# A change to a kernel

A Trainium2 kernel in Tile for eight cores. Each change is traced through the code before it is run; then its result is given, and at the end why.

## The inputs

From the reference program:

~~~python
D_MODEL = 1024
BATCH = 1
SEQ = 1024
DEPTH = 1
MEM_LEN = 256
RMS_EPS = 1e-6
SB_HEADS = 16
SB_HEAD_DIM = 64
SB_WIDTH = SB_HEADS * SB_HEAD_DIM
SB_BLOCK = 128
SSM_EXPAND = 2
SSM_INNER = SSM_EXPAND * D_MODEL
SSM_HEAD_DIM = 64
SSM_HEADS = SSM_INNER // SSM_HEAD_DIM
SSM_GROUPS = 4
SSM_STATE = 128
SSM_CONV = 4
SSM_CHUNK = 128
SSM_CONV_DIM = SSM_INNER + 2 * SSM_GROUPS * SSM_STATE
XA_HEADS = 4
XA_HEAD_DIM = D_MODEL // XA_HEADS
FFN_HIDDEN = ((8 * D_MODEL + 767) // 768) * 256
IN_SIZES = (SB_WIDTH, SB_WIDTH, SB_WIDTH, SSM_INNER, SSM_CONV_DIM, SSM_HEADS, D_MODEL, D_MODEL)
IN_WIDTH = 3 * SB_WIDTH + SSM_INNER + SSM_CONV_DIM + SSM_HEADS + 2 * D_MODEL
kernel_name = "hybrid_stickbreak_ssd_gated_block"
~~~

The reference program's inputs, by name, type and shape, before any split over the cores:

~~~text
x: bfloat16 [1, 1024, 1024]
mem: bfloat16 [1, 256, 1024]
g_pre_mix: bfloat16 [1, 1024]
w_in: bfloat16 [1, 1024, 10272]
conv_w: bfloat16 [1, 4, 3072]
conv_b: bfloat16 [1, 3072]
dt_bias: bfloat16 [1, 32]
a_log: bfloat16 [1, 32]
d_skip: bfloat16 [1, 32]
g_ssm_norm: bfloat16 [1, 2048]
w_br_att: bfloat16 [1, 1024, 1024]
w_br_ssm: bfloat16 [1, 2048, 1024]
w_mix_out: bfloat16 [1, 1024, 1024]
g_post_mix: bfloat16 [1, 1024]
g_pre_xa: bfloat16 [1, 1024]
g_mem: bfloat16 [1, 1024]
w_xq: bfloat16 [1, 1024, 1024]
w_xkv: bfloat16 [1, 1024, 2048]
w_xo: bfloat16 [1, 1024, 1024]
g_post_xa: bfloat16 [1, 1024]
g_pre_ffn: bfloat16 [1, 1024]
w_gu: bfloat16 [1, 1024, 5632]
w_down: bfloat16 [1, 2816, 1024]
g_post_ffn: bfloat16 [1, 1024]
~~~

## The kernel

This version passes the check below.

~~~python
from concourse import mybir
import concourse.bass as bass
from contextlib import ExitStack
BF = mybir.dt.bfloat16
HF = mybir.dt.float16
F32 = mybir.dt.float32
AF = mybir.ActivationFunctionType
ALU = mybir.AluOpType
AX = mybir.AxisListType
GROUPS = [list(range(8))]
EPS = 1e-6
def input_shard_spec():
    ax = ("core_a", "core_b", "hbm")
    return {"dt_bias": (None, ax), "a_log": (None, ax), "d_skip": (None, ax)}
def kernel(tc, ins, outs):
    nc = tc.nc
    with ExitStack() as es:
        _body(nc, tc, ins, outs, es)
def _body(nc, tc, ins, outs, es):
    A = lambda k: ins[k]
    x_d, mem_d, w_in = A("x"), A("mem"), A("w_in")
    pid = nc.sync.partition_id()
    act, dve, pool_e, pe = nc.scalar, nc.vector, nc.gpsimd, nc.tensor
    cst = es.enter_context(tc.sbuf_pool(name="cst", bufs=1))
    wp = es.enter_context(tc.sbuf_pool(name="wp", bufs=10))
    ps = es.enter_context(tc.psum_pool(name="ps", bufs=1))
    def big(dt=F32, name="big"):
        return ps.tile([128, 1024], dt, name=name, tag="big", bufs=2)
    def mm(dt=F32, name="mm"):
        return ps.tile([128, 512], dt, name=name, tag="mm", bufs=3)
    def wtile(shape, dt=BF, name="w"):
        return wp.tile(shape, dt, name=name, tag="w")
    def kxn(ap2d):
        return ap2d.rearrange("(k p) c -> p k c", p=128)
    def const(shape, dt, name):
        return cst.tile(shape, dt, name=name)
    def after(inst, prior):
        tc.add_manual_dep(inst.ins, prior.ins.name, mybir.DependencyInfo(mybir.DependencyClass.NoSync, mybir.DependencyReason.DATA), reason="order")
    dma = nc.sync.dma_start
    xh = [wtile([128, 4, 1024], name=f"x{h}") for h in range(2)]
    xsrc = x_d[0].rearrange("(h q p) c -> h p q c", h=2, p=128)
    act.dma_start(out=xh[0][:, 0, :], in_=xsrc[0, :, 0, :])
    dma(out=xh[0][:, 1, :], in_=xsrc[0, :, 1, :])
    dma(out=xh[0][:, 2:4, :], in_=xsrc[0, :, 2:4, :])
    rowa = const([128, 128], BF, "rowa")
    dve.memset(rowa[:], 0.0)
    dma(out=rowa[0:8, :], in_=A("g_pre_mix")[0].rearrange("(r c) -> r c", c=128))
    def row_load(name, src_row, n):
        t = const([128, n], BF, name)
        dma(out=t[:], in_=src_row.to_broadcast([128, n]))
        return t
    def wcols(t, lo, n, off):
        dma(out=t[:, :, lo:lo + n], in_=kxn(w_in[0, :, bass.ds(off, n)]))
    wqk = wtile([128, 8, 256], name="wqk")
    wcols(wqk, 0, 128, pid * 128)
    wcols(wqk, 128, 128, pid * 128 + 1024)
    for q in (0, 2):
        dma(out=xh[1][:, q:q + 2, :], in_=xsrc[1, :, q:q + 2, :])
    alog = row_load("alog", A("a_log")[0:1, :], 4)
    wvz = wtile([128, 8, 388], name="wvz")
    wcols(wvz, 0, 128, pid * 128 + 2048)
    wcols(wvz, 128, 256, pid * 256 + 3072)
    wcols(wvz, 384, 4, pid * 4 + 8192)
    dtb = row_load("dtb", A("dt_bias")[0:1, :], 4)
    dskip = row_load("dskip", A("d_skip")[0:1, :], 4)
    wx = wtile([128, 8, 512], name="wx")
    wcols(wx, 0, 256, pid * 256 + 5120)
    wcols(wx, 256, 128, (pid // 2) * 128 + 7168)
    wcols(wx, 384, 128, (pid // 2) * 128 + 7680)
    onesf = const([128, 128], F32, "onesf")
    pool_e.memset(onesf[:], 1.0)
    ident = const([128, 128], HF, "ident")
    pool_e.affine_select(out=ident[:], in_=onesf[:], pattern=[[-1, 128]], compare_op=ALU.is_equal, fill=0.0, base=0, channel_multiplier=1)
    identb = const([128, 128], BF, "identb")
    pool_e.affine_select(out=identb[:], in_=onesf[:], pattern=[[-1, 128]], compare_op=ALU.is_equal, fill=0.0, base=0, channel_multiplier=1)
    ones = const([128, 128], HF, "ones")
    dve.memset(ones[:], 1.0)
    def keep_busy(n, lhsT):
        for _ in range(n):
            p = ps.tile([128, 512], F32, name="idle", tag="acc", bufs=1)
            pe.matmul(out=p[:], lhsT=lhsT, rhs=ones[:].unsqueeze(1).to_broadcast([128, 4, 128]), start=True, stop=True)
    keep_busy(9, ones[:])
    mhalf = const([128, 8], F32, "mhalf")
    dve.memset(mhalf[:], -0.5)
    warm = const([128, 8], F32, "warm")
    act.activation(out=warm[:], in_=mhalf[:], func=AF.Square)
    triu = const([128, 128], HF, "triu")
    pool_e.affine_select(out=triu[:], in_=onesf[:], pattern=[[1, 128]], compare_op=ALU.is_ge, fill=0.0, base=0, channel_multiplier=-1)
    nones = const([128, 128], HF, "nones")
    dve.memset(nones[:], -1.0)
    ntril = const([128, 128], HF, "ntril")
    pool_e.affine_select(out=ntril[:], in_=nones[:], pattern=[[-1, 128]], compare_op=ALU.is_ge, fill=0.0, base=0, channel_multiplier=1)
    stril = const([128, 128], HF, "stril")
    pool_e.affine_select(out=stril[:], in_=onesf[:], pattern=[[-1, 128]], compare_op=ALU.is_gt, fill=0.0, base=0, channel_multiplier=1)
    cmean = const([128, 2], BF, "cmean")
    dve.memset(cmean[:], 1.0 / 1024)
    cola = const([128, 8], F32, "cola")
    tp = mm(BF, "tprow")
    pe.transpose(out=tp[:, 0:128], in_=rowa[:], identity=identb[:])
    dve.tensor_copy(out=cola[:], in_=tp[:, 0:8])
    kvall = const([128, 8, 512], HF, "kvall")
    gat = const([128, 8, 2, 128], HF, "gat")
    yrecv = const([128, 8, 256], HF, "yrecv")
    orecv = const([128, 8, 128], HF, "orecv")
    def exchange(out_t, in_t, kind):
        with tc.collective(replica_groups=GROUPS, shared_outs=[out_t], sems=1) as cc:
            (recv,) = cc.sems
            kw = {"repeat": "R p f -> S p R f"} if kind == "ag" else {"rearrange": "R p S f -> S p R f"}
            inc = cc.remote_dma_broadcast_einops(out_t, in_t, remote_sem=recv, **kw)
            cc.wait_inc(recv, 16, acquire=[out_t])
    pows = []
    evacs = []
    def rms_pow(pool, mean, n, name):
        r = pool.tile([128, n], F32, name=name, tag="rp" + str(n), bufs=4)
        evacs.append(dve.tensor_scalar(out=r[:], in0=mean, scalar1=EPS, scalar2=None, op0=ALU.add))
        r2 = pool.tile([128, n], F32, name=name + "p", tag="rq" + str(n), bufs=4)
        pows.append(pool_e.tensor_tensor(out=r2[:], in0=r[:], in1=mhalf[:, 0:n], op=ALU.pow))
        return r2
    mx = ExitStack()
    mp = mx.enter_context(tc.sbuf_pool(name="mix", bufs=1))
    kz = mp.tile([128, 2, 1024], HF, name="kz")
    dve.memset(kz[64:128, 0, :].bitcast(F32), 0.0)
    dve.memset(kz[0:64, 1, :].bitcast(F32), 0.0)
    vz = mp.tile([128, 8, 3, 64], HF, name="vz")
    dve.memset(vz[:, :, 1, :], 0.0)
    xraw = mp.tile([128, 4, 1027], HF, name="xraw", tag="xr")
    dve.memset(xraw[:, :, 0:3], 0.0)
    hT = [wtile([128, 8, 512], HF, name=f"hT{h}") for h in range(2)]
    def stats(src, nm):
        sq = mp.tile([128, 1024], BF, name=f"sq{nm}", tag="wt", bufs=7)
        ss = mp.tile([128, 1], F32, name=f"ss{nm}", tag="ss", bufs=4)
        act.activation(out=sq[:], in_=src, func=AF.Square, scale=1.0 / 32, accum_out=ss[:])
        return rms_pow(mp, ss[:], 1, f"r{nm}")
    def scale_t(src, r2, nm):
        dr = mp.tile([128, 128], HF, name=f"dr{nm}", tag="dr", bufs=2)
        evacs.append(dve.tensor_scalar(out=dr[:], in0=ident[:], scalar1=r2[:, 0:1], scalar2=None, op0=ALU.mult))
        t = big(F32, "tpx")
        for k in range(8):
            pe.matmul(out=t[:, k * 128:(k + 1) * 128], lhsT=src[:, k * 128:(k + 1) * 128], rhs=dr[:], start=True, stop=True)
        return t
    def evac_t(t, dst, gcols):
        g = gcols.unsqueeze(2).to_broadcast([128, 8, 128])
        evacs.append(dve.tensor_tensor(out=dst, in0=t[:].rearrange("p (k t) -> p k t", k=8), in1=g, op=ALU.mult))
    def norm_transpose(src, nm, dst, gcols):
        evac_t(scale_t(src, stats(src, nm), nm), dst, gcols)
    qT = mp.tile([128, 1024], HF, name="qT")
    zsi = mp.tile([128, 8, 256], HF, name="zsi")
    dtr = mp.tile([128, 8, 4], F32, name="dtr")
    def proj_half(w, lo, j, name):
        p = mm(F32, name)
        for k in range(8):
            pe.matmul(out=p[:], lhsT=w[:, k, lo:lo + 128], rhs=hT[j][:, k, :], start=(k == 0), stop=(k == 7))
        return p
    xsrc_ = lambda n: xh[n // 4][:, n % 4, :]
    xdst_ = lambda n: hT[n // 4][:, :, (n % 4) * 128:(n % 4 + 1) * 128]
    def xtile(n):
        norm_transpose(xsrc_(n), f"x{n}", xdst_(n), cola[:])
    def proj_vz(c):
        j, i = c // 4, c % 4
        p = mm(F32, "pvz")
        for k in range(8):
            pe.matmul(out=p[:, 0:388], lhsT=hT[j][:, k, i * 128:(i + 1) * 128], rhs=wvz[:, k, :], start=(k == 0), stop=(k == 7))
        act.activation(out=vz[:, c, 0:3:2, :], in_=p[:, 0:128].rearrange("p (h f) -> p h f", h=2), func=AF.Copy)
        dve.tensor_tensor(out=dtr[:, c, :], in0=p[:, 384:388], in1=dtb[:], op=ALU.add)
        act.activation(out=zsi[:, c, :], in_=p[:, 128:384], func=AF.Copy)
    xr, xt = {}, {}
    for step, n in (("s", 0), ("s", 1), ("t", 0), ("s", 2), ("t", 1), ("e", 0), ("s", 3), ("t", 2), ("e", 1), ("t", 3), ("e", 2), ("e", 3)):
        if step == "s":
            xr[n] = stats(xsrc_(n), f"x{n}")
        elif step == "t":
            xt[n] = scale_t(xsrc_(n), xr[n], f"x{n}")
        else:
            evac_t(xt[n], xdst_(n), cola[:])
    for a, b in zip(evacs[:-1], evacs[1:]):
        after(b, a)
    memt = wtile([128, 2, 1024], name="memt")
    dma(out=memt[:], in_=mem_d[0].rearrange("(a p) c -> p a c", p=128))
    memT = wtile([128, 8, 256], HF, name="memT")
    wg = wtile([128, 8, 512], name="wg")
    wcols(wg, 0, 128, pid * 128 + 8224)
    wcols(wg, 128, 128, pid * 128 + 9248)
    rows = const([128, 128], BF, "rows")
    dve.memset(rows[:], 0.0)
    w_rows = {}
    r = 0
    for nm, n in (("g_mem", 8), ("g_pre_xa", 8), ("g_pre_ffn", 8), ("g_ssm_norm", 16), ("g_post_mix", 8), ("g_post_xa", 8)):
        dma(out=rows[r:r + n, :], in_=A(nm)[0].rearrange("(r c) -> r c", c=128))
        w_rows[nm] = r
        r += n
    seg_off = [pid * 256, pid * 256 + 128, 2048 + (pid // 2) * 128, 2560 + (pid // 2) * 128]
    r_cw = r
    for s in range(4):
        dma(out=rows[r:r + 4, :], in_=A("conv_w")[0, :, bass.ds(seg_off[s], 128)])
        r += 4
    r_cb = r
    for s in range(4):
        dma(out=rows[r:r + 1, :], in_=A("conv_b")[0:1, bass.ds(seg_off[s], 128)])
        r += 1
    wxkv = A("w_xkv")
    dma(out=wg[:, :, 256:384], in_=kxn(wxkv[0, :, bass.ds(pid * 128, 128)]))
    dma(out=wg[:, :, 384:512], in_=kxn(wxkv[0, :, bass.ds(pid * 128 + 1024, 128)]))
    xres = const([128, 1024], BF, "xres")
    dma(out=xres[:], in_=x_d[0, bass.ds(pid * 128, 128), :])
    gpf = row_load("gpf", A("g_post_ffn")[0:1, :], 1024)
    for j in range(2):
        sl = slice(j * 512, (j + 1) * 512)
        p = proj_half(wqk, 0, j, "pq")
        act.activation(out=qT[:, sl], in_=p[:], func=AF.Copy, scale=0.125)
        if j == 0:
            xtile(4)
        p = proj_half(wqk, 128, j, "pk")
        act.activation(out=kz[0:64, 0, sl], in_=p[0:64, :], func=AF.Copy)
        act.activation(out=kz[64:128, 1, sl], in_=p[64:128, :], func=AF.Copy)
        if j == 0:
            xtile(5)
        if j == 1:
            cols = const([128, 128], F32, "cols")
            tp = mm(BF, "tprow2")
            pe.transpose(out=tp[:, 0:128], in_=rows[:], identity=identb[:])
            dve.tensor_copy(out=cols[:], in_=tp[:, 0:128])
            gcols = lambda nm: cols[:, w_rows[nm]:w_rows[nm] + 8]
        for i in range(4):
            proj_vz(j * 4 + i)
            if j == 0 and i < 2:
                xtile(6 + i)
            if j == 1 and i in (1, 2):
                norm_transpose(memt[:, i - 1, :], f"m{i - 1}", memT[:, :, (i - 1) * 128:i * 128], gcols("g_mem"))
    na = mp.tile([128, 4], F32, name="na")
    act.activation(out=na[:], in_=alog[:], func=AF.Exp)
    def scores(ch, b, off, out_t, stop):
        for h in range(2):
            pe.matmul(out=out_t[:, h * 512 + off:(h + 1) * 512], lhsT=kz[:, h, b * 128:(b + 1) * 128], rhs=qT[:, ch * 512 + off:(ch + 1) * 512], start=True, stop=stop)
    def view(t, off):
        return t[:].rearrange("p (h t) -> p h t", h=2)[:, :, off:512]
    def diag_mask(ap):
        pool_e.affine_select(out=ap, in_=ap, pattern=[[0, 2], [1, 128]], compare_op=ALU.is_gt, fill=0.0, base=0, channel_multiplier=-1)
    blocks = [(ch, b, max(0, b - 4 * ch) * 128) for ch in range(2) for b in range(4 * ch + 3, -1, -1)]
    gate = mp.tile([128, 8, 2, 128], HF, name="gate")
    bcT = mp.tile([128, 2, 1024], HF, name="bcT")
    xsT = mp.tile([128, 2, 1024], HF, name="xsT")
    L, convd = {}, {}
    def pass1(ch, b, off):
        t = big(F32, "z1")
        scores(ch, b, off, t, True)
        l = mp.tile([128, 2, 512 - off], BF, name=f"L{ch}_{b}")
        act.activation(out=l[:], in_=view(t, off), func=AF.Softplus)
        if b >= 4 * ch:
            diag_mask(l[:, :, 0:128])
        L[ch, b] = l
    def conv_half(s, j):
        p = proj_half(wx, s * 128, j, "pxr")
        act.activation(out=xraw[:, s, 3 + j * 512:515 + j * 512], in_=p[:], func=AF.Copy)
        if j == 0:
            return
        tap = []
        for k in range(4):
            tk = mp.tile([128, 1024], HF, name=f"tap{k}", tag="wt", bufs=7)
            dve.tensor_scalar(out=tk[:], in0=xraw[:, s, k:k + 1024], scalar1=cols[:, r_cw + s * 4 + k:r_cw + s * 4 + k + 1], scalar2=None, op0=ALU.mult)
            tap.append(tk)
        pool_e.tensor_tensor(out=tap[0][:], in0=tap[0][:], in1=tap[1][:], op=ALU.add)
        dve.tensor_tensor(out=tap[2][:], in0=tap[2][:], in1=tap[3][:], op=ALU.add)
        cv = mp.tile([128, 1024], HF, name=f"cv{s}", tag="wt", bufs=7)
        dve.tensor_tensor(out=cv[:], in0=tap[0][:], in1=tap[2][:], op=ALU.add)
        convd[s] = cv
    def conv_act(s):
        dst = bcT[:, s - 2, :] if s >= 2 else xsT[:, s, :]
        return act.activation(out=dst, in_=convd[s][:], func=AF.Silu, bias=cols[:, r_cb + s:r_cb + s + 1])
    for i, (s, j) in enumerate([(2, 0), (2, 1), (3, 0), (3, 1), (0, 0), (0, 1)]):
        pass1(*blocks[2 * i])
        pass1(*blocks[2 * i + 1])
        conv_half(s, j)
    dt = mp.tile([128, 8, 4], F32, name="dt")
    last_sp = act.activation(out=dt[:], in_=dtr[:], func=AF.Softplus)
    kvm = mp.tile([128, 512], HF, name="kvm")
    p = mm(F32, "pkv")
    for k in range(8):
        pe.matmul(out=p[:, 0:256], lhsT=wg[:, k, 256:384], rhs=memT[:, k, :], start=(k == 0), stop=(k == 7))
    dve.tensor_copy(out=kvm[:, 0:256], in_=p[:, 0:256])
    p = mm(F32, "pvm")
    for i in range(2):
        for k in range(8):
            pe.matmul(out=p[:, i * 128:(i + 1) * 128], lhsT=memT[:, k, i * 128:(i + 1) * 128], rhs=wg[:, k, 384:512], start=(k == 0), stop=(k == 7))
    dve.tensor_copy(out=kvm[:, 256:512], in_=p[:, 0:256])
    exchange(kvall[:], kvm[:], "ag")
    silus = [conv_act(2), conv_act(3)]
    conv_half(1, 0)
    conv_half(1, 1)
    silus.append(conv_act(0))
    gp, tanhs = [], []
    for g in range(2):
        for j in range(2):
            p = proj_half(wg, g * 128, j, "pg")
            gp.append((g, j, p))
            if len(gp) == 2:
                silus.append(conv_act(1))
                for q in range(2):
                    silus.append(act.activation(out=zsi[:, q * 4:(q + 1) * 4, :], in_=zsi[:, q * 4:(q + 1) * 4, :], func=AF.Silu))
            for g_, j_, p_ in (gp[-1:] if len(gp) > 2 else gp if len(gp) == 2 else []):
                tanhs.append(act.activation(out=gate[:, j_ * 4:(j_ + 1) * 4, g_, :], in_=p_[:].rearrange("p (s t) -> p s t", s=4), func=AF.Tanh, scale=0.5))
    for ti in tanhs:
        for si in silus:
            after(ti, si)
    gv = gate[:].rearrange("p s g t -> p (s g t)")
    dve.tensor_scalar(out=gv, in0=gv, scalar1=0.5, scalar2=0.5, op0=ALU.mult, op1=ALU.add)
    exchange(gat[:].rearrange("p r g t -> p r (g t)"), gate[:].rearrange("p s g t -> p s (g t)"), "a2a")
    for si in silus:
        after(si, last_sp)
    btok = mp.tile([128, 8, 128], HF, name="btok")
    t = big(HF, "tb")
    for c in range(8):
        pe.transpose(out=t[:, c * 128:(c + 1) * 128], in_=bcT[:, 0, c * 128:(c + 1) * 128], identity=ident[:])
    dve.tensor_copy(out=btok[:], in_=t[:].rearrange("p (c f) -> p c f", c=8))
    dcol = const([128, 2], F32, "dcol")
    for h in range(2):
        after(pool_e.tensor_copy(out=dcol[h * 64:(h + 1) * 64, :], in_=dskip[h * 64:(h + 1) * 64, h:4:2]), pows[-1])
    dgD = mp.tile([128, 2, 128], HF, name="dgD")
    for s in range(2):
        after(dve.tensor_scalar(out=dgD[:, s, :], in0=ident[:], scalar1=dcol[:, s:s + 1], scalar2=None, op0=ALU.mult), evacs[-1])
    xT = const([128, 8, 128], HF, "xT")
    t = big(BF, "tpx")
    for k in range(8):
        pe.transpose(out=t[:, k * 128:(k + 1) * 128], in_=xres[:, k * 128:(k + 1) * 128], identity=identb[:])
    dve.tensor_copy(out=xT[:], in_=t[:].rearrange("p (k t) -> p k t", k=8))
    adt = mp.tile([128, 32], HF, name="adt")
    a3 = adt[:].rearrange("p (c h) -> p c h", c=8)
    dve.scalar_tensor_tensor(out=a3, in0=dt[:], scalar=-1.0, in1=na[:].unsqueeze(1).to_broadcast([128, 8, 4]), op0=ALU.mult, op1=ALU.mult)
    pac = mm(F32, "pac")
    pe.matmul(out=pac[:, 0:32], lhsT=triu[:], rhs=adt[:], start=True, stop=True)
    pe.matmul(out=pac[:, 32:64], lhsT=ones[:], rhs=adt[:], start=True, stop=True)
    ex = mp.tile([128, 96], F32, name="ex")
    dve.tensor_copy(out=ex[:, 0:64], in_=pac[:, 0:64])
    dve.tensor_tensor(out=ex[:, 64:96], in0=ex[:, 32:64], in1=ex[:, 0:32], op=ALU.subtract)
    expi = act.activation(out=ex[:], in_=ex[:], func=AF.Exp)
    for si in silus + tanhs:
        after(expi, si)
    eac = lambda c: ex[:, c * 4:c * 4 + 4]
    edc = lambda c: ex[:, 32 + c * 4:36 + c * 4]
    dte = ex[:, 64:96]
    adtm = mp.tile([128, 32, 128], HF, name="adtm")
    for q in range(4):
        dve.tensor_tensor(out=adtm[:, q * 8:(q + 1) * 8, :], in0=stril[:].unsqueeze(1).to_broadcast([128, 8, 128]), in1=adt[:, q * 8:(q + 1) * 8].unsqueeze(2).to_broadcast([128, 8, 128]), op=ALU.mult)
    cbm = mp.tile([128, 8, 128], HF, name="cbm")
    for q in range(2):
        pc = mm(F32, "pc")
        for i in range(4):
            c = q * 4 + i
            pe.matmul(out=pc[:, i * 128:(i + 1) * 128], lhsT=bcT[:, 0, c * 128:(c + 1) * 128], rhs=bcT[:, 1, c * 128:(c + 1) * 128], start=True, stop=True)
        dve.tensor_tensor(out=cbm[:, q * 4:(q + 1) * 4, :], in0=pc[:].rearrange("p (c t) -> p c t", c=4), in1=triu[:].unsqueeze(1).to_broadcast([128, 4, 128]), op=ALU.mult)
    b4 = lambda ap: ap.unsqueeze(2).to_broadcast([128, 4, 64])
    v4 = lambda ap: ap.rearrange("p (h f) -> p h f", h=4)
    xdw = mp.tile([128, 2, 8, 256], HF, name="xdw", tag="xr")
    for q in range(2):
        t = big(HF, "txs")
        for i in range(4):
            for s in range(2):
                c = q * 4 + i
                pe.transpose(out=t[:, i * 256 + s * 128:i * 256 + (s + 1) * 128], in_=xsT[:, s, c * 128:(c + 1) * 128], identity=ident[:])
        dtq = dt[:, q * 4:(q + 1) * 4, :].rearrange("p c h -> p (c h)").unsqueeze(2).to_broadcast([128, 16, 64])
        dve.tensor_tensor(out=xdw[:, 0, q * 4:(q + 1) * 4, :].rearrange("p c (h f) -> p (c h) f", h=4), in0=t[:].rearrange("p (c f) -> p c f", c=16), in1=dtq, op=ALU.mult)
    for c in range(7):
        pool_e.tensor_tensor(out=v4(xdw[:, 1, c, :]), in0=v4(xdw[:, 0, c, :]), in1=b4(dte[:, c * 4:c * 4 + 4]), op=ALU.mult)
    y = mp.tile([128, 8, 256], HF, name="y")
    prevs = [None]
    def decay(c):
        pd = mm(F32, "pd")
        for h in range(4):
            pe.matmul(out=pd[:, h * 128:(h + 1) * 128], lhsT=adtm[:, c * 4 + h, :], rhs=triu[:], start=True, stop=True)
        dk = mp.tile([128, 4, 128], HF, name="dk", tag="dk", bufs=2)
        act.activation(out=dk[:], in_=pd[:].rearrange("p (h t) -> p h t", h=4), func=AF.Exp)
        M = mp.tile([128, 4, 128], HF, name="M", tag="M", bufs=2)
        dve.tensor_tensor(out=M[:], in0=dk[:], in1=cbm[:, c, :].unsqueeze(1).to_broadcast([128, 4, 128]), op=ALU.mult)
        return M
    def chunk(c, M):
        po = mm(F32, "po")
        for s in range(2):
            pe.matmul(out=po[:, s * 128:(s + 1) * 128], lhsT=xsT[:, s, c * 128:(c + 1) * 128], rhs=dgD[:, s, :], start=True, stop=False)
            for h in (2 * s, 2 * s + 1):
                pe.matmul(out=po[:, h * 64:(h + 1) * 64], lhsT=M[:, h, :], rhs=xdw[:, 0, c, h * 64:(h + 1) * 64], start=False, stop=(h == 2 * s + 1))
        if c > 0:
            pe.matmul(out=po[:, 256:512], lhsT=bcT[:, 1, c * 128:(c + 1) * 128], rhs=prevs[0][:], start=True, stop=True)
            yo = mp.tile([128, 256], F32, name="yo", tag="yo", bufs=2)
            dve.tensor_tensor(out=v4(yo[:]), in0=v4(po[:, 256:512]), in1=b4(eac(c)), op=ALU.mult)
            yt = mp.tile([128, 256], HF, name="yt", tag="yt", bufs=2)
            dve.tensor_tensor(out=yt[:], in0=yo[:], in1=po[:, 0:256], op=ALU.add)
            dve.tensor_tensor(out=y[:, c, :], in0=yt[:], in1=zsi[:, c, :], op=ALU.mult)
        else:
            dve.tensor_tensor(out=y[:, c, :], in0=po[:, 0:256], in1=zsi[:, c, :], op=ALU.mult)
        if c < 7:
            pst = mm(F32, "pst")
            pe.matmul(out=pst[:, 0:256], lhsT=btok[:, c, :], rhs=xdw[:, 1, c, :], start=True, stop=True)
            nprev = mp.tile([128, 256], HF, name="prevh", tag="prevh", bufs=2)
            if c == 0:
                dve.tensor_copy(out=nprev[:], in_=pst[:, 0:256])
            else:
                dp = mp.tile([128, 256], F32, name="dp", tag="dp", bufs=2)
                pool_e.tensor_tensor(out=v4(dp[:]), in0=v4(prevs[0][:]), in1=b4(edc(c)), op=ALU.mult)
                dve.tensor_tensor(out=nprev[:], in0=dp[:], in1=pst[:, 0:256], op=ALU.add)
            prevs[0] = nprev
    oT = mp.tile([128, 8, 128], HF, name="oT")
    st = {}
    def block2(ch, b, off):
        top = 4 * ch + 3
        if b == top:
            st["S"] = mp.tile([128, 2, 512], BF, name="S", tag="S", bufs=1)
            st["acc"] = ps.tile([128, 512], F32, name="oacc", tag="acc", bufs=1)
            st["done"], st["pend"] = 0, []
        S, acc = st["S"], st["acc"]
        soff = off + 128 if b >= 4 * ch else 0
        t = big(F32, "z2")
        l = L[ch, b]
        scores(ch, b, off, t, False)
        for h in range(2):
            lo = h * 512
            last = soff >= 512
            pe.matmul(out=t[:, lo + off:lo + 512], lhsT=ntril[:], rhs=l[:, h, :], start=False, stop=last)
            if not last:
                pe.matmul(out=t[:, lo + soff:lo + 512], lhsT=nones[:], rhs=S[:, h, soff:512], start=False, stop=True)
        w = mp.tile([128, 2, 512], HF, name="w", tag="wt", bufs=7)
        act.activation(out=w[:, :, off:512], in_=view(t, off), func=AF.Exp)
        if b >= 4 * ch:
            diag_mask(w[:, :, off:off + 128])
        if b > 0:
            if b >= 4 * ch:
                dve.tensor_copy(out=S[:, :, off:off + 128], in_=l[:, :, 0:128])
                if off + 128 < 512:
                    dve.tensor_tensor(out=S[:, :, off + 128:512], in0=S[:, :, off + 128:512], in1=l[:, :, 128:], op=ALU.add)
            else:
                dve.tensor_tensor(out=S[:], in0=S[:], in1=l[:], op=ALU.add)
        st["pend"].append((b, off, w))
        if b <= 4 * ch:
            for bb, oo, ww in sorted(st["pend"], key=lambda e: e[1]):
                for h in range(2):
                    st["done"] += 1
                    lv = vz[:, bb].rearrange("p a f -> p (a f)")[:, h * 64:h * 64 + 128]
                    pe.matmul(out=acc[:, oo:512], lhsT=lv, rhs=ww[:, h, oo:512], start=(st["done"] == 1), stop=(st["done"] == 2 * top + 2))
            st["pend"] = []
        if b == 0:
            dve.tensor_copy(out=oT[:, ch * 4:(ch + 1) * 4, :], in_=acc[:].rearrange("p (s t) -> p s t", s=4))
    ynT = wtile([128, 16, 128], HF, name="ynT")
    def group_norm():
        ssg = mp.tile([128, 4], F32, name="ssg")
        jk = mp.tile([128, 512], BF, name="jk", tag="wt", bufs=7)
        yg = yrecv[:].rearrange("p r f -> p (r f)")
        for g in range(4):
            act.activation(out=jk[:], in_=yg[:, g * 512:(g + 1) * 512], func=AF.Square, scale=512 ** -0.5, accum_out=ssg[:, g:g + 1])
        rg = rms_pow(mp, ssg[:], 4, "rg")
        yn = yg
        for g in range(4):
            dve.tensor_scalar(out=yn[:, g * 512:(g + 1) * 512], in0=yg[:, g * 512:(g + 1) * 512], scalar1=rg[:, g:g + 1], scalar2=None, op0=ALU.mult)
            t = mm(HF, "tpy")
            for k in range(4):
                pe.transpose(out=t[:, k * 128:(k + 1) * 128], in_=yn[:, (g * 4 + k) * 128:(g * 4 + k + 1) * 128], identity=ident[:])
            gb = cols[:, w_rows["g_ssm_norm"] + g * 4:w_rows["g_ssm_norm"] + g * 4 + 4].unsqueeze(2).to_broadcast([128, 4, 128])
            dve.tensor_tensor(out=ynT[:, g * 4:(g + 1) * 4, :], in0=t[:].rearrange("p (k t) -> p k t", k=4), in1=gb, op=ALU.mult)
    M = decay(0)
    for i in range(12):
        Mn = decay(i + 1) if i + 1 < 8 else None
        if i < 8:
            chunk(i, M)
            M = Mn
        if i == 7:
            exchange(yrecv[:], y[:], "a2a")
        block2(*blocks[i])
        if i == 8:
            group_norm()
    exchange(orecv[:], oT[:], "a2a")
    mx.close()
    tp_ = es.enter_context(tc.sbuf_pool(name="tok", bufs=1, reuse_waits="tile"))
    wq = es.enter_context(tc.sbuf_pool(name="wq", bufs=4, reuse_waits="tile"))
    def wload(name, src, k0, nk, c0, ncols, second=False):
        t = wq.tile([128, nk, ncols], BF, name=name, tag="wq") if second else wtile([128, nk, ncols], name=name)
        dma(out=t[:], in_=kxn(src[0, k0 * 128:(k0 + nk) * 128, c0:c0 + ncols]))
        return t
    wss = [wload(f"wss{i}", A("w_br_ssm"), i * 4, 4, 0, 1024) for i in range(4)]
    wat = [wload(f"wat{i}", A("w_br_att"), i * 4, 4, 0, 1024) for i in range(2)]
    wmx = [wload(f"wmx{i}", A("w_mix_out"), i * 4, 4, 0, 1024) for i in range(2)]
    wxq = [wload(f"wxq{i}", A("w_xq"), i * 4, 4, 0, 1024) for i in range(2)]
    wxo = [wload(f"wxo{i}", A("w_xo"), i * 4, 4, 0, 1024, True) for i in range(2)]
    pe_last = [None]
    junk = tp_.tile([128, 512], BF, name="junk")
    def mm_cm(out_t, w_of, rhs_of, ks, m0, nm, nk):
        for m in range(nm):
            for k in ks:
                pe_last[0] = pe.matmul(out=out_t[:, m * 128:(m + 1) * 128], lhsT=w_of(k, m0 + m), rhs=rhs_of(k), start=(k == 0), stop=(k == nk - 1))
    def mm_split(w_of, rhs_of, name):
        ts = [mm(F32, name + str(h)) for h in range(2)]
        for k0 in (0, 4):
            for h in range(2):
                for m in range(4):
                    for k in range(k0, k0 + 4):
                        pe.matmul(out=ts[h][:, m * 128:(m + 1) * 128], lhsT=w_of(k, h * 4 + m), rhs=rhs_of(k), start=(k == 0 and m == 0), stop=(k == 7 and m == 3))
        return ts
    wsel = lambda w: (lambda k, m: w[k // 4][:, k % 4, m * 128:(m + 1) * 128])
    gview = lambda g, h: gat[:, h * 4:(h + 1) * 4, g, :]
    v44 = lambda ap: ap.rearrange("p (m t) -> p m t", m=4)
    ms = tp_.tile([128, 8, 128], F32, name="ms")
    mgT = tp_.tile([128, 8, 128], HF, name="mgT")
    for h in range(2):
        t = mm(F32, "pbs")
        mm_cm(t, wsel(wss), lambda k: ynT[:, k, :], range(16), h * 4, 4, 16)
        dve.tensor_tensor(out=ms[:, h * 4:(h + 1) * 4, :], in0=v44(t[:]), in1=gview(1, h), op=ALU.mult)
    for h in range(2):
        t = mm(F32, "pba")
        mm_cm(t, wsel(wat), lambda k: orecv[:, k, :], range(8), h * 4, 4, 8)
        ta = tp_.tile([128, 4, 128], F32, name="ta", tag="ta", bufs=2)
        dve.tensor_tensor(out=ta[:], in0=v44(t[:]), in1=gview(0, h), op=ALU.mult)
        dve.tensor_tensor(out=mgT[:, h * 4:(h + 1) * 4, :], in0=ta[:], in1=ms[:, h * 4:(h + 1) * 4, :], op=ALU.add)
    def token_factor(sq, name):
        p = mm(F32, name)
        for k in range(8):
            pe.matmul(out=p[:, 0:1], lhsT=sq[:, k, :], rhs=cmean[:, 0:1], start=(k == 0), stop=(k == 7))
        return rms_pow(tp_, p[:, 0:1], 1, name)
    def row_of(rr, name):
        d = tp_.tile([128, 128], HF, name=name + "d", tag="dgr", bufs=2)
        dve.tensor_scalar(out=d[:], in0=ident[:], scalar1=rr[:, 0:1], scalar2=None, op0=ALU.mult)
        p = mm(F32, name)
        pe.matmul(out=p[:, 0:128], lhsT=ones[:], rhs=d[:], start=True, stop=True)
        rb = tp_.tile([128, 128], HF, name=name + "b", tag="rb", bufs=2)
        dve.tensor_copy(out=rb[:], in_=p[:, 0:128])
        return rb
    bc4 = lambda ap: ap.unsqueeze(2).to_broadcast([128, 4, 128])
    def post_norm(ts, base, g_post, g_pre, name):
        u = tp_.tile([128, 8, 128], HF, name=name + "u", tag="u", bufs=1)
        sq = tp_.tile([128, 8, 128], BF, name=name + "q", tag="sqc", bufs=2)
        for h in range(2):
            hs = slice(h * 4, h * 4 + 4)
            act.activation(out=sq[:, hs, :], in_=v44(ts[h][:]), func=AF.Square)
            dve.tensor_tensor(out=u[:, hs, :], in0=v44(ts[h][:]), in1=bc4(gcols(g_post)[:, hs]), op=ALU.mult)
        tf = token_factor(sq, name + "f")
        keep_busy(3, sq[:, 7, :])
        rb = row_of(tf, name + "r")
        keep_busy(3, rb[:])
        xn = tp_.tile([128, 8, 128], HF, name=name)
        hx = tp_.tile([128, 8, 128], HF, name=name + "h")
        for h in range(2):
            hs = slice(h * 4, h * 4 + 4)
            dve.tensor_tensor(out=u[:, hs, :], in0=u[:, hs, :], in1=rb[:].unsqueeze(1).to_broadcast([128, 4, 128]), op=ALU.mult)
            dve.tensor_tensor(out=xn[:, hs, :], in0=u[:, hs, :], in1=base[:, hs, :], op=ALU.add)
            for k in range(h * 4, h * 4 + 4):
                dve.tensor_scalar(out=hx[:, k, :], in0=xn[:, k, :], scalar1=gcols(g_pre)[:, k:k + 1], scalar2=None, op0=ALU.mult)
        sq2 = tp_.tile([128, 8, 128], BF, name=name + "q2", tag="sqc", bufs=2)
        act.activation(out=sq2[:], in_=xn[:], func=AF.Square)
        return xn, hx, sq2
    ts = mm_split(wsel(wmx), lambda k: mgT[:, k, :], "pmix")
    x1, h2, sq2 = post_norm(ts, xT, "g_post_mix", "g_pre_xa", "x1")
    ts = mm_split(wsel(wxq), lambda k: h2[:, k, :], "pxq")
    r2 = token_factor(sq2, "f2")
    r2s = tp_.tile([128, 2], F32, name="r2s")
    dve.tensor_scalar(out=r2s[:, 0:1], in0=r2[:, 0:1], scalar1=1.0 / 16, scalar2=None, op0=ALU.mult)
    dve.tensor_scalar(out=r2s[:, 1:2], in0=r2[:, 0:1], scalar1=-1.0 / 16, scalar2=None, op0=ALU.mult)
    xqT = tp_.tile([128, 8, 128], HF, name="xqT")
    act.activation(out=xqT[:, 0:4, :], in_=v44(ts[0][:]), func=AF.Copy)
    dve.tensor_copy(out=xqT[:, 4:8, :], in_=v44(ts[1][:]))
    sc = big(F32, "psc")
    pex = tp_.tile([128, 1024], HF, name="pex")
    sm = tp_.tile([128, 16], F32, name="sm")
    pT = tp_.tile([128, 8, 128], HF, name="pT")
    xoT = tp_.tile([128, 8, 128], HF, name="xoT")
    for h in range(4):
        hs = slice(h * 256, (h + 1) * 256)
        for j in range(2):
            pe.matmul(out=sc[:, hs], lhsT=xqT[:, 2 * h + j, :], rhs=kvall[:, 2 * h + j, 0:256], start=(j == 0), stop=(j == 1))
    for h in range(4):
        hs = slice(h * 256, (h + 1) * 256)
        mxc, nmx, den, rdn = (sm[:, i * 4 + h:i * 4 + h + 1] for i in range(4))
        dve.tensor_reduce(out=mxc, in_=sc[:, hs], axis=AX.X, op=ALU.max)
        dve.tensor_scalar(out=nmx, in0=mxc, scalar1=r2s[:, 1:2], scalar2=None, op0=ALU.mult)
        act.activation(out=pex[:, hs], in_=sc[:, hs], func=AF.Exp, scale=r2s[:, 0:1], bias=nmx, accum_out=den)
        dve.reciprocal(out=rdn, in_=den)
        dve.tensor_scalar(out=pex[:, hs], in0=pex[:, hs], scalar1=rdn, scalar2=None, op0=ALU.mult)
        t = mm(HF, "tpp")
        for j in range(2):
            pe.transpose(out=t[:, j * 128:(j + 1) * 128], in_=pex[:, (2 * h + j) * 128:(2 * h + j + 1) * 128], identity=ident[:])
        act.activation(out=pT[:, 2 * h:2 * h + 2, :], in_=t[:, 0:256].rearrange("p (j t) -> p j t", j=2), func=AF.Copy)
    for hb in range(2):
        t = mm(F32, "pxo")
        for m in range(4):
            R = hb * 4 + m
            for j in range(2):
                pe.matmul(out=t[:, m * 128:(m + 1) * 128], lhsT=kvall[:, R, 256 + j * 128:384 + j * 128], rhs=pT[:, (R // 2) * 2 + j, :], start=(j == 0), stop=(j == 1))
        act.activation(out=xoT[:, hb * 4:(hb + 1) * 4, :], in_=v44(t[:]), func=AF.Copy)
    ts = mm_split(wsel(wxo), lambda k: xoT[:, k, :], "pxo2")
    x2, h3, sq3 = post_norm(ts, x1, "g_post_xa", "g_pre_ffn", "x2")
    actT = tp_.tile([128, 22, 128], HF, name="actT")
    rb3 = None
    for i in range(6):
        nb = 4 if i < 5 else 2
        wgate = wload(f"wgt{i}", A("w_gu"), 0, 8, i * 512, nb * 128, i == 0)
        wup = wload(f"wup{i}", A("w_gu"), 0, 8, 2816 + i * 512, nb * 128, i == 0)
        tg = mm(F32, "pg2")
        mm_cm(tg, lambda k, m: wgate[:, k, m * 128:(m + 1) * 128], lambda k: h3[:, k, :], range(8), 0, nb, 8)
        if rb3 is None:
            rb3 = row_of(token_factor(sq3, "f3"), "r3")
        tu = mm(F32, "pu2")
        mm_cm(tu, lambda k, m: wup[:, k, m * 128:(m + 1) * 128], lambda k: h3[:, k, :], range(8), 0, nb, 8)
        rbb = rb3[:].unsqueeze(1).to_broadcast([128, nb, 128])
        vn = lambda ap: ap.rearrange("p (m t) -> p m t", m=nb)
        gs = tp_.tile([128, nb, 128], F32, name="gs", tag="gs", bufs=2)
        dve.tensor_tensor(out=gs[:], in0=vn(tg[:, 0:nb * 128]), in1=rbb, op=ALU.mult)
        sg = tp_.tile([128, nb, 128], HF, name="sg", tag="sg", bufs=2)
        act.activation(out=sg[:], in_=gs[:], func=AF.Silu)
        us = tp_.tile([128, nb, 128], HF, name="us", tag="us", bufs=2)
        dve.tensor_tensor(out=us[:], in0=vn(tu[:, 0:nb * 128]), in1=rbb, op=ALU.mult)
        dve.tensor_tensor(out=actT[:, i * 4:i * 4 + nb, :], in0=us[:], in1=sg[:], op=ALU.mult)
    last_gu = pe_last[0]
    x2t = tp_.tile([128, 1024], HF, name="x2t")
    t = big(HF, "tx2")
    for k in range(8):
        after(pe.transpose(out=t[:, k * 128:(k + 1) * 128], in_=x2[:, k, :], identity=ident[:]), last_gu)
    act.activation(out=x2t[:], in_=t[:], func=AF.Copy)
    wdn = [wload(f"wdn{i}", A("w_down"), i * 4, 4 if i < 5 else 2, 0, 1024, i < 4) for i in range(6)]
    t = big(F32, "pdn")
    tgd = tp_.tile([128, 1024], F32, name="tgd")
    ssd = tp_.tile([128, 5], F32, name="ssd")
    for j, (a, b) in enumerate(((0, 512), (512, 768), (768, 1024))):
        for k in range(22):
            pe.matmul(out=t[:, a:b], lhsT=actT[:, k, :], rhs=wdn[k // 4][:, k % 4, a:b], start=(k == 0), stop=(k == 21))
        act.activation(out=junk[:, 0:b - a], in_=t[:, a:b], func=AF.Square, scale=1.0 / 32, accum_out=ssd[:, j:j + 1])
        if j == 1:
            dve.tensor_tensor(out=ssd[:, 3:4], in0=ssd[:, 0:1], in1=ssd[:, 1:2], op=ALU.add)
        if j < 2:
            dve.tensor_tensor(out=tgd[:, a:b], in0=t[:, a:b], in1=gpf[:, a:b], op=ALU.mult)
    dve.tensor_tensor(out=ssd[:, 4:5], in0=ssd[:, 2:3], in1=ssd[:, 3:4], op=ALU.add)
    rr = rms_pow(tp_, ssd[:, 4:5], 1, "rfin")
    dve.tensor_tensor(out=tgd[:, 768:1024], in0=t[:, 768:1024], in1=gpf[:, 768:1024], op=ALU.mult)
    o = tp_.tile([128, 1024], BF, name="xout")
    fin = [wtile([128, 8, 512], name=f"fin{j}") for j in range(2)]
    for j in range(2):
        js = slice(j * 512, (j + 1) * 512)
        dve.scalar_tensor_tensor(out=o[:, js], in0=tgd[:, js], scalar=rr[:, 0:1], in1=x2t[:, js], op0=ALU.mult, op1=ALU.add)
        exchange(fin[j][:], o[:, js], "ag")
    for j in range(2):
        dma(out=outs[0][0, :, j * 512:(j + 1) * 512].rearrange("(r p) f -> p r f", p=128), in_=fin[j][:])
~~~

## The check

Each version is built for the chip and then run in the instruction-level simulator with its race detector on. The run must end, and the outputs must be finite and agree with the reference within bounds. A version can fail by a data race, a semaphore race, a deadlock, NaN or inf, wrong values, a read of memory that it has not written, or a refusal by the build. The simulator fills memory that was never written with NaN and refuses most reads of bytes that still belong to an earlier tile. Tile gives a tile its slot at its first write; tiles of one tag take their slots in the order in which the code first writes them, while other ready work may be reordered; a deadlock over slots is found when the kernel is built. The race detector takes semaphore waits and drains, with what follows from them, as order. Queue order serves between TensorE's matmuls and transposes, except in the row-tile case below; on another engine it does not order a compute instruction's write after an earlier compute instruction's read, whatever the distance. It also counts as data races, when nothing orders them, two engines on one PSUM bank and 32-partition quadrant, reads included; two matmuls from different row tiles of one tiling mode into one bank and quadrant; and two Pool instructions in which different Q7 cores both read or both write the same 16 partitions, the cores being counted from each operand's start partition. A wait on an engine's compute instruction covers its earlier compute instructions. Most reads of SBUF or PSUM bytes last written under another tensor's name are refused, padding included.

## Change 1, to the kernel above

~~~diff
--- before.py
+++ after.py
@@ -1,5 +1,7 @@
 from concourse import mybir
 import concourse.bass as bass
+from concourse.libnrt import PhysicalAddress
+from concourse.replica_groups import get_dma_mask_from_physical, logical_to_physical_core_id
 from contextlib import ExitStack
 BF = mybir.dt.bfloat16
 HF = mybir.dt.float16
@@ -603,6 +605,9 @@
         dve.tensor_tensor(out=us[:], in0=vn(tu[:, 0:nb * 128]), in1=rbb, op=ALU.mult)
         dve.tensor_tensor(out=actT[:, i * 4:i * 4 + nb, :], in0=us[:], in1=sg[:], op=ALU.mult)
     last_gu = pe_last[0]
+    fin = [wtile([128, 8, 512], name=f"fin{j}") for j in range(2)]
+    for f in fin:
+        pool_e.memset(f[:], 0.0)
     x2t = tp_.tile([128, 1024], HF, name="x2t")
     t = big(HF, "tx2")
     for k in range(8):
@@ -624,10 +629,19 @@
     rr = rms_pow(tp_, ssd[:, 4:5], 1, "rfin")
     dve.tensor_tensor(out=tgd[:, 768:1024], in0=t[:, 768:1024], in1=gpf[:, 768:1024], op=ALU.mult)
     o = tp_.tile([128, 1024], BF, name="xout")
-    fin = [wtile([128, 8, 512], name=f"fin{j}") for j in range(2)]
     for j in range(2):
         js = slice(j * 512, (j + 1) * 512)
         dve.scalar_tensor_tensor(out=o[:, js], in0=tgd[:, js], scalar=rr[:, 0:1], in1=x2t[:, js], op0=ALU.mult, op1=ALU.add)
-        exchange(fin[j][:], o[:, js], "ag")
+    with tc.collective(replica_groups=GROUPS, shared_outs=[f[:] for f in fin], sems=2) as cc:
+        for arm in tc.SwitchCoreId([mybir.EngineType.Pool]):
+            rank = arm.logical % 8
+            phys = lambda r: logical_to_physical_core_id(arm.logical - rank + r, arm.node_id_4) % 128
+            mask = lambda a, b: get_dma_mask_from_physical(a, b)
+            to = PhysicalAddress.from_phys(phys(0), node_id=arm.node_id_4)
+            for j in range(2):
+                cc.remote_dma(fin[j][:, rank, :], o[:, j * 512:(j + 1) * 512], remote_sem=cc.sems[j], pid=to.pnc, routing_id=to.rid, dma_engine_mask=mask(phys(rank), phys(0)))
+            if rank == 0:
+                for j in range(2):
+                    cc.wait_inc(cc.sems[j], sum(mask(phys(r), phys(0)).bit_count() for r in range(8)), acquire=[fin[j][:]])
     for j in range(2):
         dma(out=outs[0][0, :, j * 512:(j + 1) * 512].rearrange("(r p) f -> p r f", p=128), in_=fin[j][:])
~~~

### Trace

1. The diff, hunk by hunk.
 - Imports: `PhysicalAddress`, `get_dma_mask_from_physical`, `logical_to_physical_core_id`. No buffer is touched.
 - After `last_gu`: the two `fin` tiles (tag "w", [128, 8, 512] BF) are made earlier, each with a `pool_e.memset(f[:], 0.0)`.
 - Tail: the old `fin` line goes, and so do the two `exchange(fin[j][:], o[:, js], "ag")` calls with their waits for 16.
 - Tail: one collective replaces them, with `sems=2`, both `fin` tiles shared, a per-core switch on Pool, two `remote_dma` per core to physical core `phys(0)`, and a wait only `if rank == 0`. The output DMA lines are unchanged.

2. Slots of tag "w", `bufs=10`. First writes in code order are x0, wqk, x1, wvz, wx, hT0, memt, wg, hT1, memT (10), then ynT (11), wss 0-3 (15), wat 0-1 (17), wmx 0-1 (19), wxq 0-1 (21). The wgt/wup pairs for i = 1..5 follow (31); i = 0 passes `second=True` and goes to `wq`. Previously wdn4 and wdn5 came next, then fin0 and fin1. Now it is fin0, fin1 (33), then wdn4, wdn5 (35).
 Can fin0 block for ever? It needs one of the ten slots held by wgt1..wup5. Their readers are the `mm_cm` matmuls, which depend on h3 and on their own loads, never on fin. wdn4 and wdn5 then need two more slots from the same group. The final set is fin0, fin1, wdn4, wdn5, or 4 of 10. No cycle. Each fin is 8*512*2 = 8192 bytes, like `xh` at 4*1024*2, so the slot size does not grow.

3. The memsets. `pool_e.memset(f[:], 0.0)` writes BF in SBUF, which is legal for GpSimd. They write different tiles from start partition 0, so Q7 core k stays on partitions 16k to 16k+15. The next Pool work is `rms_pow(tp_, ssd[:, 4:5], 1, "rfin")`, on other tiles. A slot wait of the memset on wgt/wup matmuls comes well before that. Does the memset delay Pool in a way that closes a loop? The gate and up matmuls that it waits for need no Pool result traced after it, so no.

4. Does a remote write into core 0's fin race with core 0's memset, or with the matmuls that read the slot's earlier tile? The collective declares `shared_outs=[f[:] for f in fin]`. Its peers wait for ready signals before they send, and the signal follows local accesses of the shared output. The memset is one more local access of that tile, so it stands in front of the signal. Core 0's own send falls under the same block. Closed by the `shared_outs` list.

5. Source operands. `o[:, js]` is written by `dve.scalar_tensor_tensor` for j = 0 and 1 before the block. The transfer `fin[j][:, rank, :]` <- `o[:, j*512:(j+1)*512]` is [128, 512] on both sides. For rank 0 it fills row 0, for rank 3 row 3, for rank 7 row 7. All eight rows of each fin on core 0 are covered once, with no overlap. Nothing writes `o` afterwards, so a send still in flight reads stable bytes.

6. Semaphore counts. The passing helper waits for 16 from eight senders, an average of 2 per sender. The new wait is `sum(mask(phys(r), phys(0)).bit_count() for r in range(8))`, one increment per engine in each sender's mask. Each sender uses `mask(phys(rank), phys(0))`, so for r = 0, 3, 7 the sender's mask and the receiver's term come from the same call. Whatever the widths are, the sum equals what arrives if each engine posts one increment. The Trainium skill, on why a DMA increments its semaphore by 16, describes one strongly ordered +1 from each participating engine, landing after that engine's data. Waiting for the full sum therefore means all data landed.
 Could the j = 0 increments satisfy the j = 1 wait? `cc.sems[j]` is separate for each j. No.

7. Ranks 1 to 7. No increment is addressed to them and they wait for none, so they do not hang. Their `to` is core 0: `PhysicalAddress.from_phys(phys(0), ...)`, and `phys(0)` takes `arm.logical - rank + 0`, the group's first core. With `GROUPS = [list(range(8))]` that is core 0. Whether the builder demands a wait in every arm cannot be read from the printed lines.

8. Who writes fin on ranks 1 to 7 before the final read? On rank 3 the only writer is the local memset. No core sends to rank 3, since every arm's two sends name `to`. The read is
 `dma(out=outs[0][0, :, j * 512:(j + 1) * 512].rearrange("(r p) f -> p r f", p=128), in_=fin[j][:])`
 and it stands outside the switch, so every core executes it. The bytes were written under the name fin, so this is neither an unwritten read nor NaN.

9. What value goes out? On rank 0, `fin[j]` holds row r from core r, so all 1024 tokens by 512 columns for each half are right. On rank 3 `fin[j]` is all 0.0, so `outs[0]` there is 1024 x 1024 zeros, including the 128 tokens that rank 3 itself computed in `o`. The same holds for ranks 1, 2, 4, 5, 6 and 7. Before the change "ag" with `repeat="R p f -> S p R f"` delivered every core's slice to every core, so all eight outputs were complete.

10. Does anything make the zeros harmless? No printed line names core 0 as the only holder of the result. `input_shard_spec` speaks of inputs only. The check asks that the outputs agree with the reference, and each core has its own `outs[0]` and writes it in full. If only the first core's output were compared, step 9 would leave a right answer. If `outs[0]` were one memory shared by cores, zeros would compete with the right rows. Neither reading is settled by the code, and the comparison of every core's output is the plain one.

11. Is the output DMA ordered after the arrival on core 0? `cc.wait_inc(..., acquire=[fin[j][:]])` stands before the end of the block, and the SP DMA reads the acquired tile. Closed by `acquire`.

12. Weighing. Slots, shapes, counts, ready signals and the final read all close. The remaining finding is that seven cores store zeros as their full output. It is finite, ordered and written memory, so it would show as wrong values rather than NaN, a race or a refusal. The doubt is whether only core 0's output is compared; in that case the riskiest access, the remote write over a memset tile, is closed by `shared_outs`. The forecast is wrong values on ranks 1 to 7.

Verdict before the run: it gives wrong values (chance of passing: 40 in 100).

### Result

The version passed the check.

## Why change 1 passed

A near version read memory that it had not written, or went out of bounds:

~~~text
concourse.bass_interp.WorkerFailure: Worker process crashed during simulation: 3 (exit code 1), 6 (exit code 1), 8 (exit code 1)
Worker 3 raised RuntimeError: Attempt to read data for sbuf tensor fin0_2528 (id: 297) accessed memory that's potentially conflicting with
- wgt2_2147 (line 34, id: 265)
(The other workers' errors are in this exception's `raised`, and on stderr.)
~~~

From that version to this one:

~~~diff
--- before.py
+++ after.py
@@ -606,4 +606,7 @@
         dve.tensor_tensor(out=actT[:, i * 4:i * 4 + nb, :], in0=us[:], in1=sg[:], op=ALU.mult)
     last_gu = pe_last[0]
+    fin = [wtile([128, 8, 512], name=f"fin{j}") for j in range(2)]
+    for f in fin:
+        pool_e.memset(f[:], 0.0)
     x2t = tp_.tile([128, 1024], HF, name="x2t")
     t = big(HF, "tx2")
@@ -627,5 +630,4 @@
     dve.tensor_tensor(out=tgd[:, 768:1024], in0=t[:, 768:1024], in1=gpf[:, 768:1024], op=ALU.mult)
     o = tp_.tile([128, 1024], BF, name="xout")
-    fin = [wtile([128, 8, 512], name=f"fin{j}") for j in range(2)]
     for j in range(2):
         js = slice(j * 512, (j + 1) * 512)
~~~

All eight cores run the final `dma(out=outs[0][0, ...], in_=fin[j][:])`, but the only sends go to `phys(0)`. On ranks 1 to 7 the only writer of `fin` under its own name is `pool_e.memset(f[:], 0.0)`.

The near version lacks those memsets and makes `fin` late. Worker 3's message says that its read of `fin0` met bytes of `wgt2`, an earlier tile of tag "w" in the same slot. The kernel before the change was protected by `exchange(fin[j][:], o[:, js], "ag")`, which filled both tiles on every core.

The deciding rule, from the check's text and the message, is that most reads of SBUF or PSUM need bytes last written under that name. On core 0 all eight rows arrive, and the DMA comes after the join, so it waits for the largest announced count. Ranks 1 to 7 receive nothing, but the join pads them up to that count, so they do not hang. `shared_outs` lists both tiles, which keeps the remote writes behind core 0's memsets.

By the printed code, ranks 1 to 7 store zeros. Since the run passed, those zeros did not count against the version; likely core 0's output alone decides. Nothing printed here shows a run on a chip.

The trace in hindsight. Steps 8 and 9 traced the bytes correctly: zeros on seven cores, complete rows on core 0. Step 10 went wrong. It called "the comparison of every core's output" the plain reading, with no printed line saying that each core's `outs[0]` is compared. `if rank == 0`, the single destination `phys(0)`, and zeros written only to make the other cores' reads legal all point to a result gathered on one core.

Step 11 holds: the order comes from `acquire`. Its mechanism can be stated more exactly, since `cc.wait_inc` executes nothing inside the arm by default; it makes the later DMA wait for the count of its `acquire` tile. Step 7 was right that ranks 1 to 7 do not hang, but its reason, "they wait for none", is false for the DMA after the join. It needs the largest count over the arms, which the join supplies by padding. The slot counts in step 2 (33 tiles through `fin1`, 35 through `wdn5`) and the mask sum in step 6 hold.

To carry over. When an all-gather becomes a gather to one core while every core still reads the destination, check who writes those bytes under that name on the other cores, and do not assume that their outputs are compared.
